# A change to a kernel

A Trainium2 kernel in raw Bass. Each change is traced through the code before it is run; then its result is given, and at the end why.

## The inputs

From the reference program:

~~~python
D_MODEL = 1024
BATCH = 1
SEQ = 256
DEPTH = 4
N_MIXERS = 3
CHUNK = 64
LN_EPS = 1e-5
RMS_EPS = 1e-6
L2_EPS = 1e-6
DN_ALPHA = (2 * DEPTH) ** 0.25
DN_BETA = (8 * DEPTH) ** -0.25
D_FF = ((8 * D_MODEL + 3 * 256 - 1) // (3 * 256)) * 256
GDN_DK = 128
GDN_DV = 128
GDN_HEADS = D_MODEL // GDN_DK
GDN_KEY = GDN_HEADS * GDN_DK
GDN_VAL = GDN_HEADS * GDN_DV
GDN_CONV = 4
GDN_QKV = 2 * GDN_KEY + GDN_VAL
GDN_IN = GDN_QKV + GDN_VAL + 2 * GDN_HEADS
HGRN_DK = 128
HGRN_HEADS = D_MODEL // HGRN_DK
HGRN_DV = D_MODEL // HGRN_HEADS
HGRN_IN = 4 * D_MODEL
GLA_HEADS = 4
GLA_KEY = D_MODEL // 2
GLA_DK = GLA_KEY // GLA_HEADS
GLA_VAL = D_MODEL
GLA_DV = GLA_VAL // GLA_HEADS
GLA_RANK = 16
GLA_TAU = 16.0
GLA_IN = 2 * GLA_KEY + 2 * GLA_VAL + GLA_RANK
N_GDN = (DEPTH + 2) // 3
N_HGRN = (DEPTH + 1) // 3
N_GLA = DEPTH // 3
F32 = jnp.float32
DEPTH_2 = 2
GROUP_WIDTH = D_MODEL // 4
HEAD_DIM = 64
N_HEADS_GROUP = GROUP_WIDTH // HEAD_DIM
D_MIX = 4 * GROUP_WIDTH
MOBA_TOPK = 3
def setup_inputs(seed=0):
    out = dict(first_inputs(seed))
    for name, value in second_inputs(seed + 1).items():
        if name != "x":
            out[name + "_2"] = value
    return out
def setup_inputs(seed=0):
    import zlib
    import numpy as np
    out = dict(_drawn_inputs(seed))
    spreads = {}
    factors = {'gdn_norm_w': 7.412,
     'hgrn_lb_logits': 8.0,
     'hgrn_norm_w': 8.0,
     'gla_b_gk': 6.282,
     'gla_norm_w': 8.0,
     'ssm_conv_b_2': 4.29,
     'ffn_conv_b_2': 3.595}
    for name, (base, spread) in spreads.items():
        noise = np.random.default_rng([zlib.crc32(name.encode()), seed]).standard_normal(out[name].shape)
        drawn = base * np.exp(spread * noise) if base else spread * noise
        out[name] = __import__('jax').numpy.asarray(drawn.astype(out[name].dtype))
    for name, factor in factors.items():
        out[name] = (out[name] * factor).astype(out[name].dtype)
    return out
~~~

## The kernel

This version passes the check below. Parts that the changes do not touch are left out, as marked.

~~~python
from contextlib import ExitStack
import numpy as np
import concourse.bass as bass
from concourse import mybir
F32 = mybir.dt.float32
F32R = mybir.dt.float32r
I32 = mybir.dt.int32
U32 = mybir.dt.uint32
ACT = mybir.ActivationFunctionType
ALU = mybir.AluOpType
AX = mybir.AxisListType
P = 128
T = 256
D = 1024
KT = D // P
# ... lines 16 to 24 left out
HALF = 128
ALL = slice(0, T)
HALF2 = HALF // 2
TRI = 3 * HALF
# ... lines 29 to 35 stand in the diff
        self.marks = {}
        self.strides = {}
        self.written = None
# ... lines 39 to 54 left out
    def tick(self, *key):
        self._value()
        self.n += 1
        loop = self.book.loop
        if key:
            self.book.marks[(self.name,) + key] = (self.n, loop and loop.name)
        return self.sem, 1
    def name_also(self, *key):
        self.book.marks[(self.name,) + key] = (self.n, None)
    def at(self, *key, ago=0):
        n, name = self.book.marks[(self.name,) + key] if self.book.written else \
            self.book.marks.get((self.name,) + key, (1, None))
        if name is not None:
            stride = self.book.strides.get((name, self.name), 0)
            loop = self.book.loop
            if loop is not None and loop.name == name:
                return self.sem, (n - ago * stride) + loop.i * stride
            n += stride * (self.book.strides.get((name, "count"), 1) - 1)
        return self.sem, n
    def now(self):
        return self.sem, self._value()
# ... lines 76 to 92 left out
class Psum:
    def __init__(self, book, banks, sem):
        self.book, self.banks, self.sem = book, banks, sem
        self.next, self.uses, self.where = 0, [0] * 8, {}
    def claim(self, pe, *key, bank=None):
        b = self.next % 8 if bank is None else bank
        self.next += bank is None
        if self.uses[b]:
            pe.wait_ge(*self.book.marks.get(("free", b, self.uses[b]), (self.sem, 1)))
        self.uses[b] += 1
        self.where[key] = b, self.uses[b]
        return self.banks[b]
    def bank(self, *key):
        return self.banks[self.where[key][0]]
# ... lines 107 to 143 left out
def build(nc, A, out, book, layers=len(CHAIN)):
    book.restart()
    with ExitStack() as ctx:
# ... lines 147 to 153 left out
        def sem(name):
            return ctx.enter_context(nc.semaphore(name))
# ... lines 156 to 158 left out
        xt = sb("xt", [P, 2, D])
# ... lines 160 to 172 left out
        moments = sb("moments", [P, 2, 16])
# ... lines 174 to 186 left out
        level = sb("level", [P, 7, P])
# ... lines 188 to 191 left out
        banks = [ctx.enter_context(nc.psum_tensor(f"bank{i}", [P, 512], F32)) for i in range(8)]
# ... lines 193 to 196 left out
        at = mats[:, 8:16, :]
# ... lines 198 to 200 left out
        xh = over("xh", [P, KT, T], "inv")
        xl = over("xl", [P, KT, T], "xn")
        hid_hi = over("hid_hi", [P, 2, 2, T], "pj")
        hid_lo = over("hid_lo", [P, 2, 2, T], "yb")
        decayed_sum = flat(inv[:, 16:32, :])
        sqt = sq[:, :, :].rearrange("p (t c) n -> p t (c n)", t=2)
        gb = pj[:, 8:16, :].rearrange("p (g c) n -> p g (c n)", g=2)
# ... lines 208 to 246 left out
        def gain(n):
            return gb[:, 0, :] if n != 2 * DEPTH else flat(pj[:, 16:20, :])
        def gains_loaded(n):
            return gb_loaded, 16 * (2 * (n + 1) if n < 2 * DEPTH else n + 1 + 2 * DEPTH)
# ... lines 251 to 259 left out
        pe_unit = signal("pe_unit")
# ... lines 261 to 265 left out
        pe_norm, act_norm, dve_norm = map(signal, ("pe_norm", "act_norm", "dve_norm"))
        pe_ffn, act_ffn, dve_ffn = map(signal, ("pe_ffn", "act_ffn", "dve_ffn"))
        pe_filler = signal("pe_filler")
        psum = Psum(book, banks, out_stored)
# ... lines 270 to 272 left out
        def of_unit(sig, u, i=None):
            return sig.sem, u + 1 if i is None else i * RING + (u + 1)
# ... lines 275 to 292 left out
        for half in range(2):
# ... lines 294 to 313 left out
        def _(pe):
            unit = fillers = 0
            def products(u, outs, tiles, width, moving, first=True, last=True, i=None, high_ready=None, low_ready=None):
# ... lines 317 to 324 left out
                for step, (what, w, xin) in enumerate(orders):
# ... lines 326 to 328 left out
                    ready = high_ready if what == "high" else low_ready if what == "x low" else None
                    for j, (cols, c0, cw, tokens) in enumerate(outs):
                        for k in range(tiles):
# ... lines 332 to 334 left out
                            wk, xk = w[:, k, c0:c0 + cw], xin[:, k, tokens]
                            m = nc.tensor.matmul(cols, *((wk, xk) if tokens == ALL else (xk, wk)),
                                                 start=(first and step == 0 and k == 0 and (j % 2 == 0)),
# ... lines 338 to 353 stand in the diff
                    if what == "high" and high_ready:
                        pe.wait_ge(*high_ready)
                    if what == "x low" and low_ready:
                        pe.wait_ge(*low_ready)
                    for k in range(tiles):
                        m = nc.tensor.matmul(bank[:, 0:width], xin[:, k0 + k, rows_of], w[:, k, c * width:(c + 1) * width],
# ... lines 360 to 374 stand in the diff
                        m = token_products(u + kh, banks_[t], t, 4 * kh, 4, (xh, xl), first=(kh == 0), last=(kh == 1))
                    m.then_inc(*pe_unit.tick(*keys[kh]))
            def rows_to_channels(n, t, c, bank=None):
                b = psum.claim(pe, "xT", n, t, c, bank=bank)
                pe.wait_ge(*((x_loaded, 16) if n < 0 else dve_norm.at("normed", n, t, c)))
                src = normed_rows(n)
                for j in range(4):
                    m = nc.tensor.transpose(b[:, j * P:(j + 1) * P], src[:, t, c * CHUNK + j * P:c * CHUNK + (j + 1) * P], ident[:, :])
                m.then_inc(*pe_norm.tick("xT", n, t, c))
            def stay_awake(n, bank=None):
                nonlocal fillers
                fillers += 1
                b = psum.claim(pe, "filler", fillers, bank=psum.next % 8 if bank is None else bank)
                for _ in range(n):
                    m = nc.tensor.matmul(b[:, 0:T], ones[:, :], incl[:, 0:T], start=True, stop=True)
                m.then_inc(*pe_filler.tick())
# ... lines 391 to 396 stand in the diff
                        keys = ("unit", layer, n), ("unit", layer, n + 1)
                        if n == 0:
                            pair_after_norm(unit, pair, norm, keys)
# ... lines 400 to 405 left out
                    ready = {}
                    if n == 0:
# ... lines 408 to 410 left out
                        ready = all_rows(norm)
                    b = psum.claim(pe, "proj", layer, n)
                    left, right = b[:, 0:T], b[:, T:2 * T]
# ... lines 414 to 419 left out
                    products(unit, outs, KT, w, (xh, xl), **ready).then_inc(*pe_unit.tick("unit", layer, n))
# ... lines 421 to 427 left out
            def all_rows(norm):
                return {"high_ready": lambda k: (act_norm.at("x hi", norm, 0, k // 4), act_norm.at("x hi", norm, 1, k // 4)),
                        "low_ready": lambda k: (dve_norm.at("x lo", norm, 0, k // 4), dve_norm.at("x lo", norm, 1, k // 4))}
            def out_project(layer):
                nonlocal unit
# ... lines 433 to 464 stand in the diff
                    psum.claim(pe, "ffn", layer, b, bank=b)
                def gate_up(key, i, freed, between=None):
                    nonlocal unit
                    if freed is not None:
# ... lines 469 to 472 left out
                    m.then_inc(*pe_unit.tick("gate", layer, key))
# ... lines 474 to 476 left out
                    m = token_products(unit, banks[4], 0, 4, 4, (xh, xl), first=False, last=True, i=i)
                    m.then_inc(*pe_ffn.tick("half", layer, key))
                    m = token_products(unit, banks[5], 1, 4, 4, (xh, xl), first=False, last=True, i=i)
                    m.then_inc(*pe_unit.tick("up", layer, key))
# ... lines 481 to 496 stand in the diff
                        for t in range(2):
                            pe.wait_ge(*dve_ffn.at("hidden", layer, key, t))
                            for j in range(2):
                                m = nc.tensor.transpose(banks[6][:, j * T + t * HALF:j * T + (t + 1) * HALF],
                                                        hidt[:, t, j * P:(j + 1) * P], ident[:, :])
                        m.then_inc(*pe_ffn.tick("hidden T", layer, key))
                    return run
                def used(key, ago=0):
                    return [dve_ffn.at("hidden", layer, key, t, ago=ago) for t in range(2)]
                def low(key, ago=0):
                    return dve_ffn.at("hidden lo", layer, key, ago=ago)
                def step_down(par_, key, i, ready, **kw):
                    down(layer, hid_hi[:, par_], hid_lo[:, par_], key, i, ready, **kw)
# ... lines 510 to 517 left out
                with Loop(book, pe, f"ffn{layer}", F_PAIRS) as i:
                    gate_up("a", i, used("b", 1))
                    step_down(0, "of b", i, low("b", 1), between=hidden_to_channels("a"))
                    gate_up("b", i, used("a"))
                    step_down(1, "of a", i, low("a"), between=hidden_to_channels("b"))
                unit = u0 + RING * F_PAIRS
# ... lines 524 to 535 stand in the diff
                        b = banks[4 + 2 * par_ + part]
                        if freed is not None:
                            pe.wait_ge(*freed[part])
                        products(unit, [(b[:, 0:T], 0, P, ALL), (b[:, T:2 * T], P, P, ALL)], KT, T, (xh, xl), i=i,
                                 **(parts_ready if part == 0 else {}))\
                            .then_inc(*pe_unit.tick("gate" if part == 0 else "up", layer, key))
                        unit += 1
                def step_down(par_, key, i, step, ago=0, **kw):
                    down(layer, hid_hi[:, par_], hid_lo[:, par_], key, i, dve_ffn.at("hidden lo", layer, step, ago=ago), **kw)
                def freed_by(k, ago=0):
                    return dve_ffn.at("conv gate", layer, k, ago=ago), dve_ffn.at("conv up", layer, k, ago=ago)
# ... lines 547 to 552 stand in the diff
                    psum.claim(pe, "ffn", layer, b, bank=b)
                step_down(0, 0, None, 0, first=True)
# ... lines 555 to 557 left out
                with Loop(book, pe, f"ffn{layer}", F_PAIRS) as i:
# ... lines 559 to 561 left out
                    step_down(1, "of a", i, "a")
                unit = u0 + RING * F_PAIRS
# ... lines 564 to 571 stand in the diff
                    tiles = range(4 * g, min(4 * g + 4, PT_TILES))
                    b = psum.claim(pe, "params", g)
# ... lines 574 to 590 left out
            def gdn(layer):
# ... lines 592 to 618 left out
                for lv in range(1, 7):
                    for g in range(4):
                        b = psum.claim(pe, "cx", layer, lv, g)
                        pe.wait_ge(*pool_gdn.at("masked", layer, lv, g))
# ... lines 623 to 649 left out
                for g in range(2):
                    b = psum.claim(pe, "u1", layer, g)
                    pe.wait_ge(*dve_gdn.at("rhs", layer, g))
                    pe.wait_ge(*dve_gdn.at("XT", layer, 6, 2 + g))
                    for j in range(4 * g, 4 * g + 4):
# ... lines 655 to 660 stand in the diff
                    for j in (2 * g, 2 * g + 1):
                        m = values(b[:, (j % 2) * T:(j % 2 + 1) * T], u(0, j), u(1, j), at[:, j, :])
# ... lines 663 to 666 left out
            def gdn_scores(layer, h):
                pe.wait_ge(*dve_gdn.at("kbeta", layer, h))
# ... lines 669 to 690 left out
            def head_norm(layer, g, act_sig, pe_sig, both):
                b = psum.claim(pe, "o2", layer, g)
                pe.wait_ge(*act_sig.at("o2", layer, g))
# ... lines 694 to 708 left out
            def gla(layer, kind):
                heads = 8 if kind == "hgrn" else 4
# ... lines 711 to 714 left out
                for lv in range(-1, 7):
# ... lines 716 to 720 left out
                    for g in range(heads // 2):
# ... lines 722 to 726 left out
                        m.then_inc(*pe_gla.tick("level", layer, lv, g))
                pe.wait_ge(*dve_gla.at("decayed", layer, 7))
                src = at_level(7)
                for g in range(heads // 4):
                    b = psum.claim(pe, "cross", layer, g)
                    for j in range(4):
                        h = 4 * g + j
# ... lines 734 to 739 stand in the diff
                    for j in (2 * g, 2 * g + 1):
                        m = values(b[:, (j % 2) * T:(j % 2 + 1) * T], vb[:, 0, j * P:(j + 1) * P],
# ... lines 742 to 746 left out
            def four(layer):
# ... lines 748 to 751 left out
                nc.tensor.matmul(b[:, T:2 * T], ones[:, :], sq[:, 2, :], start=True, stop=True)\
                    .then_inc(*pe_four.tick("c2", layer))
# ... lines 754 to 841 left out
                for h in range(4):
                    b = psum.claim(pe, "tail", layer, h)
                    pe.wait_ge(*pool_four.at("log1mb", layer, h))
                    l1 = sb_l1[:, h, :]
                    nc.tensor.matmul(b[:, 0:T], later[:, :], l1[:, 0:T], start=True, stop=False, skip_group_check=True)
# ... lines 847 to 852 stand in the diff
                    mats = at if m < 2 else at2
                    for h in range(4):
                        c = m * T + h * 64
                        last = values(b[64 * (h % 2):64 * (h % 2) + 64, (h // 2) * T:(h // 2 + 1) * T],
                                      vb[:, 0, c:c + 64], vb[:, 1, c:c + 64], mats[:, 4 * (m % 2) + h, :])
                    last.then_inc(*pe_four.tick("o", layer, m))
# ... lines 859 to 877 left out
            for layer, (kind, _) in enumerate(CHAIN[:layers]):
                if kind == "four":
                    project(layer, kind, 2 * layer)
                    stay_awake(FILL["c2"])
# ... lines 882 to 890 stand in the diff
                        stay_awake(FILL[kind])
# ... lines 892 to 900 stand in the diff
            def load(dst, src, i=None):
                nonlocal unit
                if unit >= RING:
                    sp.wait_ge(*of_unit(pe_unit, unit - RING, i))
                half = dst.shape[1] // 2
                for part in (slice(0, half), slice(half, 2 * half)):
                    sp.dma_start(dst[:, part], src[:, part]).then_inc(w_loaded[unit % RING], 16)
                unit += 1
# ... lines 909 to 911 left out
            def half_columns(w, l, c0, kh):
                src = w[l, kh * CHUNK:(kh + 1) * CHUNK, c0:c0 + CHUNK].rearrange("(k p) n -> p k n", p=P)
                return ring[:, unit % RING, :].rearrange("p (k n) -> p k n", k=4), src
# ... lines 915 to 917 left out
            def norm_rows(n):
# ... lines 919 to 921 left out
                for j, name in enumerate(names):
                    sp.dma_start(gain(n) if j == 0 else gb[:, 1, :], A[name][l:l + 1, :].to_broadcast([P, D])).then_inc(gb_loaded, 16)
# ... lines 924 to 929 left out
            sp.dma_start(xt[:, :, :], A["x"][0].rearrange("(t p) n -> p t n", p=P)).then_inc(x_loaded, 16)
            for layer, (kind, l) in enumerate(CHAIN[:layers]):
                w_in, w_out = {"gdn": ("gdn_w_in", "gdn_w_out"), "hgrn": ("hgrn_w_in", "hgrn_w_out"),
                               "gla": ("gla_w_in", "gla_w_out"), "four": ("w_in_2", "w_out_2")}[kind]
                if kind == "gla":
                    sp.wait_ge(*pe_gdn.at("o", 0, 3))
                    sp.dma_start(wgk2, A["gla_w_gk2"][l, :, :]).then_inc(gk_loaded, 16)
# ... lines 937 to 945 left out
                if kind == "four":
                    sp.wait_ge(*(pe_gdn.at("o", layer - 1, 3) if layer == DEPTH else pe_four.at("o", layer - 1, 2)))
                    for dst, src in ((mlaw[:, 0:384], A["mla_w_uq_2"][l, 0:P, :]), (mlaw[0:64, 384:768], A["mla_w_uq_2"][l, P:P + 64, :]),
# ... lines 949 to 955 stand in the diff
                w_up = f_in[fl, :, :].rearrange("(k p) n -> p k n", p=P)
                w_down = f_out[fl, :, :].rearrange("(k p) n -> p k n", p=P)
                def ffn_load(what, s, i=None):
                    slot = ring[:, unit % RING, :]
                    step = s if i is None else i * 2 + s
                    if what == "down":
                        load(slot.rearrange("p (k n) -> p k n", k=2), w_down[:, bass.ds(step * 2, 2), :], i)
                    elif layer < DEPTH:
                        kh = what == "up"
# ... lines 965 to 979 left out
                if layer < len(CHAIN) - 1:
                    sp.wait_ge(*dve_norm.at("normed", ffn_norm, 1, 1))
# ... lines 982 to 990 left out
            for t in range(2):
                for c in range(2):
                    cols_of = slice(c * CHUNK, (c + 1) * CHUNK)
                    sp.wait_ge(*dve_norm.at("residual", 2 * layers, t, c))
                    sp.dma_start(out[0, t * HALF:(t + 1) * HALF, cols_of], xt[:, t, cols_of]).then_inc(out_stored, 16)
            sp.wait_ge(out_stored, 16 * 4)
        @block.gpsimd
        def _(pool):
# ... lines 999 to 1044 left out
            def split(count, i=None):
                nonlocal unit
                for _ in range(min(count, len(sizes) - unit)):
                    part = slice(sizes[unit] * DVE_SHARE // 8, sizes[unit])
                    pool.wait_ge(*of_unit(dve_hi, unit, i))
                    g.tensor_tensor(w_lo[:, unit % RING, part], ring[:, unit % RING, part], w_hi[:, unit % HI, part], ALU.subtract).then_inc(*pool_lo.tick())
                    unit += 1
# ... lines 1052 to 1109 left out
        def _(act):
# ... lines 1111 to 1137 left out
            def project(layer, kind, l):
                for n, (c0, w, how, name, idx) in enumerate(units_in(kind)):
# ... lines 1140 to 1142 left out
                    if how == "tok1":
                        act.wait_ge(*pe_unit.at("unit", layer, n))
# ... lines 1145 to 1171 left out
                    act.wait_ge(*pe_unit.at("unit", layer, n))
# ... lines 1173 to 1211 left out
            def layer_norm(n, is_input=True):
                s = act_norm
                for t in range(2):
                    act.wait_ge(*dve_norm.at("moments", n, t))
                    run(s, moments[:, t, 14:15], moments[:, t, 13:14], ACT.Ln, bias=const[:, C_LN_EPS:C_LN_EPS + 1])
                    act.wait_ge(*s.now())
                    run(s, moments[:, t, 15:16], moments[:, t, 14:15], ACT.Exp, "rstd", n, t, scale=-0.5)
# ... lines 1219 to 1225 stand in the diff
                    run(s, stat[:, c, :], xt[:, t, c * CHUNK:(c + 1) * CHUNK], ACT.Square, scale=1.0 / 32,
                        accum_out=moments[:, t, c:c + 1])
                    act.wait_ge(*s.now())
                    if c == 0:
                        run(s, moments[:, t, 2:3], moments[:, t, 0:1], ACT.Identity, bias=const[:, C_RMS_EPS:C_RMS_EPS + 1])
                    else:
# ... lines 1232 to 1240 stand in the diff
                def step(par_, key):
                    for t in range(2):
                        act.wait_ge(*(pe_ffn.at("half", layer, key) if t == 0 else pe_unit.at("up", layer, key)))
                        run(act_ffn, gactt[:, t, :], banks[t if key == 0 else 4 + t][:, 0:T], ACT.Silu, "gated", layer, key, t)
                    act.wait_ge(*pe_ffn.at("hidden T", layer, key))
                    run(act_ffn, flat(hid_hi[:, par_]), banks[6][:, :], ACT.Copy, "hidden hi", layer, key)
# ... lines 1247 to 1253 left out
            def conv_ffn(layer):
                def gated(par_, key, before):
                    act.wait_ge(*dve_ffn.at("conv gate", layer, key))
# ... lines 1257 to 1267 left out
            def head_norms(layer, sig, pe_sig, dve_sig, both, inv_dv):
                w = T if both else 2 * T
                def squares(g):
                    act.wait_ge(*pe_sig.at("o", layer, g))
                    run(sig, two(sq, g), psum.bank("o", layer, g)[:, :], ACT.Square, "o2", layer, g)
                def high(g):
                    act.wait_ge(*dve_sig.at("mixed", layer, g))
# ... lines 1275 to 1305 left out
            def gdn(layer, l):
# ... lines 1307 to 1335 left out
            def gla_decays(layer, kind):
                s = act_gla
                heads = 8 if kind == "hgrn" else 4
# ... lines 1339 to 1372 left out
            def gla(layer, kind, l):
                s = act_gla
                heads = 8 if kind == "hgrn" else 4
# ... lines 1376 to 1381 left out
            def four(layer, l):
# ... lines 1383 to 1466 left out
                for m in (0, 1, 3, 2):
                    act.wait_ge(*dve_four.at("mixed", layer, m))
# ... lines 1469 to 1471 left out
                    rows_high(-1, t, c)
            act.wait_ge(*pool_setup.at("constants"))
            for layer, (kind, l) in enumerate(CHAIN[:layers]):
# ... lines 1475 to 1486 stand in the diff
                    project(layer, kind, l)
                    gdn(layer, l) if kind == "gdn" else gla(layer, kind, l)
                    layer_norm(mix)
# ... lines 1490 to 1493 left out
        def _(dve):
# ... lines 1495 to 1502 left out
            def stt(sig, out_, a, s1, b, op0, op1, *key):
                v.scalar_tensor_tensor(out=out_, in0=a, scalar=s1, in1=b, op0=op0, op1=op1).then_inc(*sig.tick(*key))
# ... lines 1505 to 1521 left out
            def split(count=1, i=None):
                nonlocal unit
                for _ in range(min(count, len(sizes) - unit)):
                    n, share = sizes[unit], sizes[unit] * DVE_SHARE // 8
                    w, high = ring[:, unit % RING, :], w_hi[:, unit % HI, :]
                    dve.wait_ge(*loaded(unit, i))
                    if unit >= HI:
                        dve.wait_ge(*of_unit(pe_unit, unit - HI, i))
                    v.tensor_copy(high[:, 0:n], w[:, 0:n]).then_inc(*dve_hi.tick())
                    dve.wait_ge(*of_unit(dve_hi, unit, i))
                    v.tensor_tensor(w_lo[:, unit % RING, 0:share], w[:, 0:share], high[:, 0:share], ALU.subtract).then_inc(*dve_lo.tick())
                    unit += 1
            def hidden_parts(par_, *key):
                high, low, src = flat(hid_hi[:, par_]), flat(hid_lo[:, par_]), flat(hid[:, par_])
                dve.wait_ge(*dve_ffn.now())
                v.tensor_copy(high, src).then_inc(*dve_ffn.tick())
                dve.wait_ge(*dve_ffn.now())
# ... lines 1539 to 1566 left out
            def project(layer, kind, l):
                for n, (c0, w, how, name, idx) in enumerate(units_in(kind)):
# ... lines 1569 to 1582 left out
                    dve.wait_ge(*pe_unit.at("unit", layer, n))
# ... lines 1584 to 1587 left out
            def residual(n, key, scale, t, c):
                if key[0] == "out":
                    dve.wait_ge(*(pe_norm.at("out", key[1], t, c) if t == 0 else pe_unit.at("out", key[1], c, 1)))
                    where = "out", key[1], t, c
                else:
                    dve.wait_ge(*(pe_norm.at("down", key[1], t, c) if (t, c) != (1, 1) else pe_unit.at("down", key[1], "last")))
                    where = "ffn", key[1], 2 * t + c
                xc = xt[:, t, c * CHUNK:(c + 1) * CHUNK]
                if scale is None:
                    tt(dve_norm, xc, xc, psum.bank(*where)[:, :], ALU.add, "residual", n, t, c)
                else:
                    stt(dve_norm, xc, xc, scale, psum.bank(*where)[:, :], ALU.mult, ALU.add, "residual", n, t, c)
                psum.release(dve_norm, *where)
            def low_rows(n, t, c):
                dve.wait_ge(*act_norm.at("x hi", n, t, c))
                of = slice(t * HALF, (t + 1) * HALF)
                tt(dve_norm, xl[:, 4 * c:4 * c + 4, of], psum.bank("xT", n, t, c)[:, :].rearrange("p (k n) -> p k n", k=4),
                   xh[:, 4 * c:4 * c + 4, of], ALU.subtract, "x lo", n, t, c)
                psum.release(dve_norm, "xT", n, t, c)
            def layer_norm(n, key, is_input=True):
                s = dve_norm
                def chunk(t, c):
# ... lines 1610 to 1674 stand in the diff
                    split()
            def ffn(layer, l):
                nonlocal unit
                s = dve_ffn
                conv_ffn = layer >= DEPTH
                def step(par_, key, i, f0):
                    if not conv_ffn:
# ... lines 1682 to 1686 left out
                        dve.wait_ge(*act_ffn.at("hidden hi", layer, key))
                        tt(s, flat(hid_lo[:, par_]), banks[6][:, :], flat(hid_hi[:, par_]), ALU.subtract, "hidden lo", layer, key)
                        return
                    for part, what in enumerate(("gate", "up")):
                        split(1, i)
                        b = banks[4 + 2 * par_ + part]
                        dve.wait_ge(*pe_unit.at(what, layer, key))
# ... lines 1694 to 1708 left out
                with Loop(book, dve, f"ffn{layer}", F_PAIRS) as i:
                    step(1, "a", i, 6)
                    split(1, i)
# ... lines 1712 to 1720 stand in the diff
            def head_norms(layer, sig, act_sig, pe_sig, both, w_col, w_step):
                dve.wait_ge(*act_proj.at("gate", layer, 6))
                for g in range(4):
# ... lines 1724 to 1726 left out
                    dve.wait_ge(*act_sig.at("rstd", layer, g))
# ... lines 1728 to 1736 left out
            def mixed_low(layer, sig, act_sig, order):
                for g in order:
                    dve.wait_ge(*act_sig.at("mixed hi", layer, g))
# ... lines 1740 to 1760 left out
            def gdn(layer, l):
# ... lines 1762 to 1816 left out
            def gla(layer, kind, l):
                s = dve_gla
                heads = 8 if kind == "hgrn" else 4
# ... lines 1820 to 1902 left out
                def masked(lv):
# ... lines 1904 to 1928 left out
            def four(layer, l):
# ... lines 1930 to 1984 left out
                def rope(r):
# ... lines 1986 to 1989 left out
                    half = oc4[0:n, r % 4, :].rearrange("p (a n) -> p a n", a=2)
# ... lines 1991 to 2058 left out
            for layer, (kind, l) in enumerate(CHAIN[:layers]):
                mix, after = 2 * layer, 2 * layer + 1
# ... lines 2061 to 2090 left out
def write(nc, arrays, book, layers=len(CHAIN)):
    A = {n: nc.dram_tensor(f"in_{n}_dram", a.shape, mybir.dt.from_np(a.dtype), kind="ExternalInput").ap()
# ... lines 2093 to 2106 left out
~~~

## The check

Each version is built for the chip and then run in the instruction-level simulator with its race detector on. The run must end, and the outputs must be finite and agree with the reference within bounds. A version can fail by a data race, a semaphore race, a deadlock, NaN or inf, wrong values, a read of memory that it has not written, or a refusal by the build. The simulator fills memory that was never written with NaN and refuses most reads of bytes that still belong to an earlier tile.

## Change 1, to the kernel above

~~~diff
--- before.py
+++ after.py
@@ -29,7 +29,7 @@
 TWO_PI = [6.28125, 0.0019350051879882812]
 TWO_PI.append(float(2 * np.pi - sum(TWO_PI)))
 CHAIN = [("gdn", 0), ("hgrn", 0), ("gla", 0), ("gdn", 1), ("four", 0), ("four", 1)]
-FILL = {"residual": 3, "out": 2, "mixed": 9, "gdn": 5, "c2": 7, "kbeta": 5, "masked": 4, "level": 6, "softmax": 2}
+FILL = {"mixed": 9, "gdn": 5, "c2": 7, "kbeta": 5, "masked": 4, "level": 6, "softmax": 2}
 CHUNK = 4 * P
 class Book:
     def __init__(self):
@@ -338,16 +338,18 @@
                                                  stop=(last and step == 2 and k == tiles - 1), skip_group_check=True)
                 return m
             def token_products(u, bank, t, k0, tiles, moving, c=0, width=CHUNK, first=True, last=True, i=None,
-                               high_ready=None, low_ready=None):
+                               high_ready=None, low_ready=None, low_last=True, after_high=None):
                 w_high = w_hi[:, u % HI, 0:SLOT].rearrange("p (k n) -> p k n", k=tiles)
                 w_low = w_lo[:, u % RING, 0:SLOT].rearrange("p (k n) -> p k n", k=tiles)
                 x_high, x_low = moving
                 rows_of = slice(t * HALF, (t + 1) * HALF)
                 pe.wait_ge(*of_unit(dve_hi, u, i))
                 orders = [("high", w_high, x_high), ("x low", w_high, x_low), ("w low", w_low, x_high)]
-                if low_ready:
+                if low_ready and low_last:
                     orders[1:] = orders[:0:-1]
                 for step, (what, w, xin) in enumerate(orders):
+                    if step == 1 and after_high:
+                        after_high()
                     if what == "w low":
                         pe.wait_ge(*of_unit(dve_lo, u, i))
                         pe.wait_ge(*of_unit(pool_lo, u, i))
@@ -360,15 +362,18 @@
                                              start=(first and step == 0 and k == 0), stop=(last and step == 2 and k == tiles - 1),
                                              skip_group_check=True)
                 return m
+            def half_after_norm(u, bank, t, norm, rows_banks=(None, None)):
+                rows_to_channels(norm, t, 0, rows_banks[0])
+                left = token_products(u, bank, t, 0, 4, (xh, xl), first=True, last=False,
+                                      high_ready=act_norm.at("x hi", norm, t, 0), low_ready=dve_norm.at("x lo", norm, t, 0),
+                                      after_high=lambda: rows_to_channels(norm, t, 1, rows_banks[1]))
+                right = token_products(u + 1, bank, t, 4, 4, (xh, xl), first=False, last=True, low_last=False,
+                                       high_ready=act_norm.at("x hi", norm, t, 1), low_ready=dve_norm.at("x lo", norm, t, 1))
+                return left, right
             def pair_after_norm(u, banks_, norm, keys):
-                for t in range(2):
-                    for kh in range(2):
-                        rows_to_channels(norm, t, kh)
-                    for kh in range(2):
-                        m = token_products(u + kh, banks_[t], t, 4 * kh, 4, (xh, xl), first=(kh == 0), last=(kh == 1),
-                                           high_ready=act_norm.at("x hi", norm, t, kh), low_ready=dve_norm.at("x lo", norm, t, kh))
-                        if t:
-                            m.then_inc(*pe_unit.tick(*keys[kh]))
+                half_after_norm(u, banks_[0], 0, norm)
+                for m, key in zip(half_after_norm(u, banks_[1], 1, norm), keys):
+                    m.then_inc(*pe_unit.tick(*key))
             def token_pair(u, banks_, keys):
                 for kh in range(2):
                     for t in range(2):
@@ -391,6 +396,7 @@
                 psum.release(pe_filler, "filler", fillers)
             def project(layer, kind, norm):
                 nonlocal unit
+                psum.next = 4
                 for n, (c0, w, how, name, idx) in enumerate(units_in(kind)):
                     if how == "tok0":
                         pair = [psum.claim(pe, "proj", layer, n, t) for t in range(2)]
@@ -433,32 +439,51 @@
                 act_sig, dve_sig = {"gdn": (act_gdn, dve_gdn), "four": (act_four, dve_four)}\
                     .get(CHAIN[layer][0], (act_gla, dve_gla))
                 heads = mixed_order(layer)
+                def ready(kh, t, c):
+                    if t or c:
+                        return {}
+                    return {"high_ready": act_sig.at("mixed hi", layer, heads[kh]), "low_ready": dve_sig.at("mixed lo", layer, heads[kh])}
                 for c in range(2):
-                    acc = [psum.claim(pe, "out", layer, t, c) for t in range(2)]
-                    for kh in range(2):
-                        for t in range(2):
-                            ready = {}
-                            if c == 0 and t == 0:
-                                ready = {"high_ready": act_sig.at("mixed hi", layer, heads[kh]), "low_ready": dve_sig.at("mixed lo", layer, heads[kh])}
-                            m = token_products(unit, acc[t], t, 4 * kh, 4, (xh, xl), first=(kh == 0), last=(kh == 1), **ready)
-                            if kh == 1 and t == 0:
-                                m.then_inc(*pe_norm.tick("out", layer, t, c))
-                        m.then_inc(*pe_unit.tick("out", layer, c, kh))
-                        unit += 1
+                    for t in range(2):
+                        b = psum.claim(pe, "out", layer, t, c, bank=4 + 2 * t + c)
+                        m = token_products(unit, b, t, 0, 4, (xh, xl), last=False, **ready(0, t, c))
+                    m.then_inc(*pe_unit.tick("out", layer, c, 0))
+                    unit += 1
+                for t in range(2):
+                    for c in range(2):
+                        m = token_products(unit + c, psum.bank("out", layer, t, c), t, 4, 4, (xh, xl), first=False, **ready(1, t, c))
+                        m.then_inc(*(pe_unit.tick("out", layer, c, 1) if t else pe_norm.tick("out", layer, t, c)))
+                unit += 2
             def mixed_order(layer):
                 return (1, 2) if CHAIN[layer][0] == "four" else (1, 3)
-            def down(layer, hi, lo, key, i, ready, first=False, last=False, between=None):
+            def down(layer, hi, lo, key, i, ready, first=False, between=None):
                 nonlocal unit
                 pe.wait_ge(*ready)
                 for t in range(2):
                     for c in range(2):
-                        m = token_products(unit, banks[2 * t + c], t, 0, 2, (hi, lo), c=c, first=first, last=last, i=i)
-                        if last and (t, c) != (1, 1):
-                            m.then_inc(*pe_norm.tick("down", layer, t, c))
+                        m = token_products(unit, banks[2 * t + c], t, 0, 2, (hi, lo), c=c, first=first, last=False, i=i)
                     if between and t == 0:
                         between()
                 m.then_inc(*pe_unit.tick("down", layer, key))
                 unit += 1
+            def last_downs(layer, ready, between=None):
+                nonlocal unit
+                def rows_of(n, t, c):
+                    return token_products(unit + n, banks[2 * t + c], t, 0, 2, (hid_hi[:, 1 - n], hid_lo[:, 1 - n]), c=c,
+                                          first=False, last=(n == 1))
+                pe.wait_ge(*ready[0])
+                rows_of(0, 0, 0)
+                rows_of(0, 0, 1)
+                if between:
+                    between()
+                rows_of(0, 1, 0)
+                pe.wait_ge(*ready[1])
+                for c in range(2):
+                    rows_of(1, 0, c).then_inc(*pe_norm.tick("down", layer, 0, c))
+                rows_of(0, 1, 1).then_inc(*pe_unit.tick("down", layer, 9))
+                rows_of(1, 1, 0).then_inc(*pe_norm.tick("down", layer, 1, 0))
+                rows_of(1, 1, 1).then_inc(*pe_unit.tick("down", layer, "last"))
+                unit += 2
             def ffn(layer, norm):
                 nonlocal unit
                 for b in range(4):
@@ -481,16 +506,9 @@
                     unit += 1
                 def first_gate_up():
                     nonlocal unit
-                    for t in range(2):
-                        for c in range(2):
-                            rows_to_channels(norm, t, c, bank=4 + 2 * t + c)
-                        for kh in range(2):
-                            m = token_products(unit + kh, banks[t], t, 4 * kh, 4, (xh, xl), first=(kh == 0), last=(kh == 1),
-                                               high_ready=act_norm.at("x hi", norm, t, kh), low_ready=dve_norm.at("x lo", norm, t, kh))
-                            if t == 0 and kh == 1:
-                                m.then_inc(*pe_ffn.tick("half", layer, 0))
-                            if t == 1:
-                                m.then_inc(*pe_unit.tick(("gate", "up")[kh], layer, 0))
+                    half_after_norm(unit, banks[0], 0, norm, (4, 5))[1].then_inc(*pe_ffn.tick("half", layer, 0))
+                    for m, key in zip(half_after_norm(unit, banks[1], 1, norm, (6, 7)), ("gate", "up")):
+                        m.then_inc(*pe_unit.tick(key, layer, 0))
                     unit += 2
                 def hidden_to_channels(key, ago=0):
                     def run():
@@ -524,12 +542,9 @@
                 gate_up(9, None, used("b"))
                 step_down(0, 8, None, low("b"), between=hidden_to_channels(9))
                 gate_up(10, None, used(9))
-                step_down(1, 9, None, low(9), between=hidden_to_channels(10))
-                step_down(0, "last", None, low(10), last=True)
+                last_downs(layer, (low(9), low(10)), between=hidden_to_channels(10))
             def conv_ffn(layer, norm):
                 nonlocal unit
-                for b in range(4, 8):
-                    psum.claim(pe, "ffn", layer, b, bank=b)
                 def gate_up(par_, key, i, freed, parts_ready={}):
                     nonlocal unit
                     for part in range(2):
@@ -547,6 +562,8 @@
                 for t in range(2):
                     for c in range(2):
                         rows_to_channels(norm, t, c, bank=2 * t + c)
+                for b in range(4, 8):
+                    psum.claim(pe, "ffn", layer, b, bank=b)
                 gate_up(0, 0, None, None, all_rows(norm))
                 gate_up(1, 1, None, None)
                 for b in range(4):
@@ -564,8 +581,7 @@
                 gate_up(1, 9, None, freed_by("a"))
                 step_down(0, 8, None, "b")
                 gate_up(0, 10, None, freed_by("b"))
-                step_down(1, 9, None, 9)
-                step_down(0, "last", None, 10, last=True)
+                last_downs(layer, (dve_ffn.at("hidden lo", layer, 9), dve_ffn.at("hidden lo", layer, 10)))
             def params_to_columns():
                 pe.wait_ge(param_loaded, 16 * len(PARAM_LOADS))
                 for g in range(3):
@@ -655,6 +671,7 @@
                         m = nc.tensor.matmul(b[:, (j % 4) * P:(j % 4 + 1) * P], inv[:, 24 + j, :],
                                              vb[:, 1, j * P:(j + 1) * P], start=True, stop=True)
                     m.then_inc(*pe_gdn.tick("u1", layer, g))
+                psum.next = 4
                 for g in range(4):
                     b = psum.claim(pe, "o", layer, g)
                     pe.wait_ge(*act_gdn.at("u1", layer, g // 2))
@@ -734,6 +751,7 @@
                         m = nc.tensor.matmul(b[:, j * P:(j + 1) * P], src[:, h, 0:HALF], src[:, h, HALF:T],
                                              start=True, stop=True)
                     m.then_inc(*pe_gla.tick("cross", layer, g))
+                psum.next = 4
                 for g in range(4):
                     b = psum.claim(pe, "o", layer, g)
                     pe.wait_ge(*dve_gla.at("causal", layer))
@@ -847,6 +865,7 @@
                     nc.tensor.matmul(b[:, HALF:T], ones[:, :], l1[:, T:TRI], start=False, stop=True, skip_group_check=True)
                     nc.tensor.matmul(b[:, T:TRI], later[:, :], l1[:, T:TRI], start=True, stop=True)\
                         .then_inc(*pe_four.tick("tail", layer, h))
+                psum.next = 4
                 for m in (0, 1, 3, 2):
                     b = psum.claim(pe, "o", layer, m)
                     pe.wait_ge(*(act_four if m < 2 else pool_four if m == 2 else dve_four).at("causal", layer, m))
@@ -882,9 +901,7 @@
                     four(layer)
                     stay_awake(FILL["mixed"])
                     out_project(layer)
-                    stay_awake(FILL["out"])
                     conv_ffn(layer, 2 * layer + 1)
-                    stay_awake(FILL["residual"], bank=7)
                 else:
                     project(layer, kind, 2 * layer - 1)
                     if kind == "gdn":
@@ -892,9 +909,7 @@
                     gdn(layer) if kind == "gdn" else gla(layer, kind)
                     stay_awake(FILL["mixed"])
                     out_project(layer)
-                    stay_awake(FILL["out"])
                     ffn(layer, 2 * layer)
-                    stay_awake(FILL["residual"], bank=7)
         @block.sync
         def _(sp):
             unit = 0
@@ -949,7 +964,7 @@
                                      (mlaw[:, 768:1280], A["mla_w_ukv_2"][l, :, :])):
                         sp.dma_start(dst, src).then_inc(mla_loaded, 16)
                 for n in range(4):
-                    load(*half_columns(A[w_out], l, n // 2 * CHUNK, n % 2))
+                    load(*half_columns(A[w_out], l, n % 2 * CHUNK, n // 2))
                 f_in, f_out, fl = (A["ffn_w_in"], A["ffn_w_down"], layer) if layer < DEPTH else \
                     (A["ffn_w_in_2"], A["ffn_w_out_2"], l)
                 F = F_TILES * P
@@ -1219,7 +1234,7 @@
                     for c in range(2):
                         if is_input:
                             rows_high(n, t, c)
-            def rms_norm(n, ready, order):
+            def rms_norm(n, ready):
                 s = act_norm
                 def squares(t, c):
                     act.wait_ge(*ready(t, c))
@@ -1232,9 +1247,9 @@
                         run(s, moments[:, t, 3:4], moments[:, t, 1:2], ACT.Ln, bias=moments[:, t, 2:3])
                         act.wait_ge(*s.now())
                         run(s, moments[:, t, 15:16], moments[:, t, 3:4], ACT.Exp, "rstd", n, t, scale=-0.5)
-                for t, c in order:
-                    squares(t, c)
                 for t in range(2):
+                    for c in range(2):
+                        squares(t, c)
                     for c in range(2):
                         rows_high(n, t, c)
             def ffn(layer):
@@ -1475,12 +1490,12 @@
                 mix, after = 2 * layer, 2 * layer + 1
                 if kind == "four":
                     if layer == DEPTH:
-                        rms_norm(mix, lambda t, c: dve_norm.at("normed", mix - 1, t, c), ((0, 0), (0, 1), (1, 0), (1, 1)))
+                        rms_norm(mix, lambda t, c: dve_norm.at("normed", mix - 1, t, c))
                     else:
-                        rms_norm(mix, lambda t, c: dve_norm.at("residual", mix, t, c), ((0, 0), (0, 1), (1, 0), (1, 1)))
+                        rms_norm(mix, lambda t, c: dve_norm.at("residual", mix, t, c))
                     project(layer, kind, l)
                     four(layer, l)
-                    rms_norm(after, lambda t, c: dve_norm.at("residual", after, t, c), ((0, 0), (1, 0), (0, 1), (1, 1)))
+                    rms_norm(after, lambda t, c: dve_norm.at("residual", after, t, c))
                     conv_ffn(layer)
                     log_exp_tables()
                 else:
@@ -1610,65 +1625,59 @@
                     residual(n, key, DN_ALPHA, t, c)
                     dve.wait_ge(*s.now())
                     v.bn_stats(moments[:, t, 6 * c:6 * c + 6], xt[:, t, c * CHUNK:(c + 1) * CHUNK]).then_inc(*s.tick())
-                def centred(t):
+                def mean(t):
                     dve.wait_ge(*s.now())
                     v.bn_aggr(moments[:, t, 12:14], moments[:, t, 0:12]).then_inc(*s.tick("moments", n, t))
                     dve.wait_ge(*s.now())
                     dve.wait_ge(*gains_loaded(n))
-                    for c in range(2):
-                        of = slice(c * CHUNK, (c + 1) * CHUNK)
-                        stt(s, sqt[:, t, of], xt[:, t, of], moments[:, t, 12:13], gain(n)[:, of], ALU.subtract, ALU.mult, "centred", n, t, c)
-                def normed(t):
+                def normed(t, c):
+                    of = slice(c * CHUNK, (c + 1) * CHUNK)
+                    stt(s, sqt[:, t, of], xt[:, t, of], moments[:, t, 12:13], gain(n)[:, of], ALU.subtract, ALU.mult)
+                    dve.wait_ge(*s.now())
                     dve.wait_ge(*act_norm.at("rstd", n, t))
-                    for c in range(2):
-                        of = slice(c * CHUNK, (c + 1) * CHUNK)
-                        dve.wait_ge(*s.at("centred", n, t, c))
-                        stt(s, xt[:, t, of], sqt[:, t, of], moments[:, t, 15:16], gb[:, 1, of], ALU.mult, ALU.add, "normed", n, t, c)
+                    stt(s, xt[:, t, of], sqt[:, t, of], moments[:, t, 15:16], gb[:, 1, of], ALU.mult, ALU.add, "normed", n, t, c)
                 if key[0] == "out":
                     split(2)
-                    chunk(0, 0)
-                    chunk(1, 0)
-                    split()
-                    chunk(0, 1)
-                else:
-                    chunk(0, 0)
-                    chunk(0, 1)
-                centred(0)
-                normed(0)
-                if key[0] != "out":
-                    chunk(1, 0)
-                chunk(1, 1)
-                centred(1)
+                chunk(0, 0)
+                chunk(0, 1)
+                mean(0)
+                normed(0, 0)
+                normed(0, 1)
+                split()
+                chunk(1, 0)
                 if is_input:
                     low_rows(n, 0, 0)
                     low_rows(n, 0, 1)
-                normed(1)
+                chunk(1, 1)
+                mean(1)
+                normed(1, 0)
+                normed(1, 1)
                 if is_input:
                     low_rows(n, 1, 0)
                     low_rows(n, 1, 1)
                 split()
             def rms_norm(n, key):
                 s = dve_norm
-                if key is not None and key[0] == "out":
-                    split(2)
-                    residual(n, key, None, 0, 0)
-                    residual(n, key, None, 1, 0)
-                    split()
-                    residual(n, key, None, 0, 1)
-                    residual(n, key, None, 1, 1)
-                elif key is not None:
-                    for t in range(2):
-                        for c in range(2):
-                            residual(n, key, None, t, c)
-                dve.wait_ge(*gains_loaded(n))
-                for t in range(2):
+                def normed(t):
                     dve.wait_ge(*act_norm.at("rstd", n, t))
                     for c in range(2):
                         of = slice(c * CHUNK, (c + 1) * CHUNK)
                         stt(s, sqt[:, t, of], xt[:, t, of], moments[:, t, 15:16], gain(n)[:, of], ALU.mult, ALU.mult, "normed", n, t, c)
-                    if t:
-                        low_rows(n, 0, 0)
-                        low_rows(n, 0, 1)
+                if key is not None:
+                    if key[0] == "out":
+                        split(2)
+                    residual(n, key, None, 0, 0)
+                    residual(n, key, None, 0, 1)
+                dve.wait_ge(*gains_loaded(n))
+                normed(0)
+                if key is not None:
+                    split()
+                    residual(n, key, None, 1, 0)
+                low_rows(n, 0, 0)
+                low_rows(n, 0, 1)
+                if key is not None:
+                    residual(n, key, None, 1, 1)
+                normed(1)
                 low_rows(n, 1, 0)
                 low_rows(n, 1, 1)
                 if key is not None:
@@ -1712,9 +1721,9 @@
                     step(0, "b", i, 8)
                     split(1, i)
                 unit = u0 + RING * F_PAIRS
-                for k in (9, 10):
-                    step(k % 2, k, None, 2 * k)
-                    split()
+                step(1, 9, None, 18)
+                split()
+                step(0, 10, None, 20)
                 dve.wait_ge(*s.now())
                 for b in range(4, 8):
                     psum.release(s, "ffn", layer, b)
~~~

### Trace

1. Hunks in order.
- `FILL` loses "residual" and "out".
- `token_products` gains `low_last` and `after_high`. `half_after_norm` is new, with 2 weight units and transposes inside the product stream. `pair_after_norm` uses it.
- `project` sets `psum.next = 4`.
- `out_project` goes to banks 4+2t+c, with unit order (c0,kh0), (c1,kh0), (c0,kh1), (c1,kh1).
- `down` loses `last`. `last_downs` merges the last two down units.
- `first_gate_up` uses `half_after_norm` with banks 4..7.
- `conv_ffn` claims banks 4..7 after its transposes.
- "o" starts at bank 4 in three mixers.
- Two fillers per layer are removed.
- The SP load order of `w_out` changes.
- ACT `rms_norm` is ordered by t.
- DVE `layer_norm` and `rms_norm` are reordered, and one `split()` moves out of the ffn tail.

2. Does the load order match the use? SP loads n=0..3 with column `n % 2` and row half `n // 2`: (c0,kh0), (c1,kh0), (c0,kh1), (c1,kh1). PE uses u0 for c=0 and u0+1 for c=1, then `unit + c` = u0+2, u0+3 with k0=4. They agree.

3. `of_unit(pe_unit, u)` is u+1, so ticks must come one per unit and in order. In `out_project` the first two ticks follow t=1 of each c. Then t=0 ticks `pe_norm` twice, and t=1 ticks `pe_unit` for u0+2 and u0+3, each after that unit's last matmul. The keys ("out", layer, t=0, c) on `pe_norm` and ("out", layer, c, 1) on `pe_unit` are those `residual` waits on. Four ticks, four units.

4. Accumulation in `out_project`: each (t,c) has its own bank. kh=0 starts it (`first` defaults to True), and kh=1 has `first=False`, adding into the same bank. Only one start touches a bank, so no zero region is cleared under another group.

5. `last_downs`: n=0 uses `hid_hi[:, 1]`, where key 9 went, and n=1 uses index 0, where key 10 went. Bank 2t+c receives n=0 before n=1 in every case: (0,0) and (0,1) first, then n=1 there; (1,0) n=0 early; (1,1) n=0 just before the "down", 9 tick. That tick follows all four products of unit n=0, because matmuls complete in program order, as the Trainium skill's TensorE page states. The "last" tick follows all of n=1. `residual` waits on `pe_norm` for (0,0), (0,1), (1,0) and on the unit tick for (1,1). All are produced.

6. `between` transposes key 10 into bank 6. The preceding `pe.wait_ge(*ready[0])` is "hidden lo" of key 9, the last printed DVE read of bank 6. No collision there.

7. Split counts on DVE. Norm after "out": old 2+1+1, new `split(2)`, `split()`, final `split()` = 4. After "down": old tail split plus final split; new middle plus final. `rms_norm` with a key matches this, and with None it has none, as before. The totals agree.

8. Can a split come too late? Let S be the out-projection units already split on entry. New chunk(0,1) needs u0+3 with only `split(2)` before it, so S ≥ 2 is required; the old order, with `split()` before chunk(0,1), needed S ≥ 1. The mixer splits and HI are in left-out lines, so S cannot be formed. After the ffn, each conv step shows two splits plus the loop's one. Through step 10 that is S+31 units, and the last down is index 32, which needs S ≥ 2. This stays open as a risk, not a finding.

9. The opposite bound: a split in step 10 waits on `pe_unit` HI units back. The down 9 tick now waits for "hidden lo" 10. The conv step's second split is index S+30, needing unit S+30−HI ≤ 30, so HI ≥ S. HI must divide the loop's six units because slots are fixed there; HI=3 with S=2 would satisfy both bounds. The constants are left out.

10. `xh` holds both mixer output and the next norm's rows. Could ACT overwrite t=0 rows while PE reads them? ACT's high rows read the "xT" bank of transposes that stand after all out matmuls in PE order, so the tick implies those reads are finished. `xl` is written by `low_rows`, which waits on "x hi". Ordered.

11. Deadlock by banks, ffn entry: out holds 4..7 and ffn claims 0..3. Rows (0,0) claim bank 4 and (0,1) bank 5, freed by residual(0,0) and residual(0,1), both before DVE needs x hi of t=0. DVE then runs chunk(1,0), whose product PE has already issued, before `low_rows(n, 0, 0)`. `low_rows(n, 0, 1)` needs xT(0,1), issued in `after_high` after the left high products; those need only x hi(0,0) and the split. Rows t=1 use 6 and 7, freed by chunk(1,0) and chunk(1,1), which do not wait for them. No cycle.

12. conv_ffn: transposes claim 0..3 while out holds 4..7. DVE does `low_rows(n, 0, *)` before residual(1,1), which frees bank 7. Claiming 4..7 first would close a cycle, but `for b in range(4, 8)` now stands after the transposes.

13. project: ffn down results sit in 0..3. `psum.next = 4` gives the pair banks 4,5 and rows 6,7,0,1. Banks 4..7 are released by DVE at the ffn end, before the norm; 0 and 1 by residual(0,*), before t=1 rows need them. For gdn, rows take 4..7, then proj takes bank 0. No wait on banks 2 or 3 arises before chunk(1,*).

14. "o" starts at bank 4, then out in 4,6,5,7: each claim waits for the bank's earlier release, which follows from work whose PE inputs are earlier. For gdn and gla, o2 lands in 6,0,2,3 and the filler then claims bank 4, also waiting on a release.

15. DVE `normed(t, c)` writes `sqt`, waits `s.now()`, then writes xt. In rms, reading xt after residual is covered by the "rstd" wait, which waited on the residual ticks. ACT squares for t=1 reuse `stat` on the same engine after `s.now()` waits. "centred" has no remaining printed reader.

16. `half_after_norm`: start is at left k=0, and stop at right step 2. `low_last=False` keeps "x low" second on the right, with its wait in the same loop. All three product terms remain, so values hold.

17. Weighing: bookkeeping, bank order and unit order agree on both sides. The riskiest new access is `xh` being rewritten for t=0 while out t=1 runs, closed by the PE order before the "xT" tick. The residual danger is a hang if S were below 2. The forecast is a pass.

Verdict before the run: it passes the check (chance of passing: 79 in 100).

### Result

The version passed the check. It also gave the right result on a Trainium2 chip.

## Why change 1 passed

A near version deadlocked:

~~~text
DeadlockException: Deadlock detected!
simulate(): machine quiescent with 30 timeline(s) still parked — deadlock:
  core 0 I-13994: parked on SemWait { wait: SyncWait { sync_type: semaphore, id: 117, ant_name: Some("pe_unit"), wait_mode: sem_ge_imm, wait_value: Some(228), wait_reg: None }, receive_overhead_ns: 0 }
  core 0 I-15099: parked on SemWait { wait: SyncWait { sync_type: semaphore, id: 118, ant_name: Some("dve_hi"), wait_mode: sem_ge_imm, wait_value: Some(230), wait_reg: None }, receive_overhead_ns: 35 }
[cut]
~~~

From that version to this one:

~~~diff
--- before.py
+++ after.py
@@ -546,6 +546,4 @@
             def conv_ffn(layer, norm):
                 nonlocal unit
-                for b in range(4, 8):
-                    psum.claim(pe, "ffn", layer, b, bank=b)
                 def gate_up(par_, key, i, freed, parts_ready={}):
                     nonlocal unit
@@ -565,4 +563,6 @@
                     for c in range(2):
                         rows_to_channels(norm, t, c, bank=2 * t + c)
+                for b in range(4, 8):
+                    psum.claim(pe, "ffn", layer, b, bank=b)
                 gate_up(0, 0, None, None, all_rows(norm))
                 gate_up(1, 1, None, None)
~~~

The tight place is entry to `conv_ffn`. `out_project` now leaves its results in `bank=4 + 2 * t + c`, so (1,1) holds bank 7 until DVE's `residual(n, key, None, 1, 1)` releases it. The new DVE `rms_norm` runs `low_rows(n, 0, 0)` and `low_rows(n, 0, 1)` before that residual; each waits for ACT's "x hi", which needs PE's "xT" transposes.

In this version the transposes claim `bank=2 * t + c`, banks 0 to 3. Only after them comes `for b in range(4, 8):` with its claims, so PE issues "xT" without needing bank 7.

The near version put that loop first. PE then waited for bank 7, DVE for "x hi" and ACT for "xT": a cycle. Only that loop's place differs, and the message reports a deadlock. Its visible waits, on `pe_unit` 228 and `dve_hi` 230, are likely downstream of the stopped PE and DVE; the cut text does not name the PE wait.

The kernel before the change also claimed first, but its DVE ran all four residuals before any `low_rows`, so the "out" banks, which were not yet fixed at 4 to 7, were all freed independently of "xT". The rule comes from the code: `claim` makes PE wait for the bank's earlier release, in program order.

The trace in hindsight. The forecast was right. Step 12 decided it: it names `low_rows` before residual(1,1), which frees bank 7, and says claiming 4..7 first would close a cycle. The near run shows exactly that order deadlocking. 

Recounts agree: out banks 4, 6, 5, 7; four splits around an "out" norm before and after; S of at least 2 for chunk(0,1); HI of at least S in the conv tail. Steps 8 and 9 rest on left-out lines for S and HI; the pass settles that these waits are met, though not their values. Step 13's claim for "gdn" that rows take 4..7 also rests on left-out lines.

To carry over. When results move to fixed PSUM banks and the consumer's releases are reordered, check for each claim whether its release stands behind work that needs instructions the claiming engine issues only after that claim.
